# A change to a kernel

A Trainium2 kernel in raw Bass. Each change is traced through the code before it is run; then its result is given, and at the end why.

## The inputs

From the reference program:

~~~python
D_MODEL = 2048
BATCH = 1
SEQ = 256
DEPTH = 1
HEAD_DIM = 64
NSA_HEADS = 16
NSA_KV_HEADS = 2
NSA_HPG = NSA_HEADS // NSA_KV_HEADS
CMP_LEN = 32
CMP_STRIDE = 16
CMP_HIDDEN = 128
SLC_BLOCK = 64
N_SELECT = 16
NSA_WINDOW = 512
FORCE_BONUS = 1e4
SWA_HEADS = 16
SWA_KV_HEADS = 2
SWA_HPG = SWA_HEADS // SWA_KV_HEADS
SWA_WINDOW = 128
REL_BUCKETS = 32
REL_EXACT = 16
REL_MAX_DIST = 2048
PEER_HEADS = 8
PEER_NKEYS = 128
PEER_EXPERTS = PEER_NKEYS * PEER_NKEYS
PEER_QDIM = 256
PEER_TOPK = 16
PEER_CHUNK = 128
Q_BLOCK = 128
NEG = -1e30
RMS_EPS = 1e-6
NSA_Q_W = NSA_HEADS * HEAD_DIM
NSA_KV_W = NSA_KV_HEADS * HEAD_DIM
NSA_GATE_W = NSA_HEADS * 3
SWA_Q_W = SWA_HEADS * HEAD_DIM
SWA_KV_W = SWA_KV_HEADS * HEAD_DIM
MIX_WIDTH = NSA_Q_W + SWA_Q_W
PROJ_SPLITS = (NSA_Q_W, NSA_KV_W, NSA_KV_W, NSA_KV_W, NSA_KV_W, NSA_KV_W, NSA_KV_W, NSA_GATE_W, SWA_Q_W, SWA_KV_W, SWA_KV_W)
PROJ_WIDTH = sum(PROJ_SPLITS)
SLC_OFFSETS = (-1, 0, 1, 2, 3)
MIX_WIDTH_2 = D_MODEL
EPS = 1e-6
def setup_inputs(seed=0):
    out = dict(first_inputs(seed))
    for name, value in second_inputs(seed + 1).items():
        if name != "x":
            out[name + "_2"] = value
    return out
def setup_inputs(seed=0):
    import zlib
    import numpy as np
    out = dict(_drawn_inputs(seed))
    spreads = {}
    factors = {'attn_norm': 5.153,
     'cmp_pos_k': 8.0,
     'sinks': 4.802,
     'ffn_norm': 6.681,
     'norm1_w_2': 2.882,
     'q_norm_w_2': 8.0,
     'k_norm_w_2': 8.0,
     'ssm_conv_b_2': 3.158,
     'ssm_norm_w_2': 4.712,
     'norm2_w_2': 4.253,
     'ffn_conv_b_2': 4.591,
     'd_skip_2': 29.767}
    for name, (base, spread) in spreads.items():
        noise = np.random.default_rng([zlib.crc32(name.encode()), seed]).standard_normal(out[name].shape)
        drawn = base * np.exp(spread * noise) if base else spread * noise
        out[name] = jnp.asarray(drawn.astype(out[name].dtype))
    for name, factor in factors.items():
        out[name] = (out[name] * factor).astype(out[name].dtype)
    return out
~~~

## The kernel

This version passes the check below. Parts that the changes do not touch are left out, as marked.

~~~python
import math
from contextlib import ExitStack
import numpy as np
import concourse.bass as bass
from concourse import mybir
P = 128
T = 256
TT = T // P
D = 2048
KT = D // P
TILE = 2048
RAW = 2
HALF = TILE // 2
SPLIT = 4
LOOKAHEAD = 3
QUAD = 8
N = 512
# ... lines 18 to 20 left out
HEADS = 16
DH = 64
GROUP_HEADS = 8
CMP_LEN, CMP_STRIDE, CMP_HIDDEN = 32, 16, 128
# ... lines 25 to 32 left out
PEER_HEADS, PEER_KEYS, TOPK = 8, 128, 16
# ... lines 34 to 46 left out
FF_GROUPS = 22
EXPERT_QUADS = EXPERT_TILES // 4
CHOICE_QUADS = 12
PICK_ROWS = 4
GATE_QUADS = 16
# ... lines 52 to 61 stand in the diff
U32 = mybir.dt.uint32
ALU = mybir.AluOpType
ACT = mybir.ActivationFunctionType
AX = mybir.AxisListType
def build(nc, ins, out):
    ctx = ExitStack()
    with ctx:
        def sb(name, shape, dt=F32):
            return ctx.enter_context(nc.sbuf_tensor(name, shape, dt))
        def sem(name):
            return ctx.enter_context(nc.semaphore(name))
# ... lines 73 to 77 left out
        act_both = sb("act_both", [P, KT, 2, T], F32R)
        act_high, act_low = act_both[:, :, 0, :], act_both[:, :, 1, :]
# ... lines 80 to 85 left out
        bank = ctx.enter_context(nc.psum_tensor("bank", [P, 8, N], F32))
# ... lines 87 to 92 left out
        token_scale = sb("token_scale", [P, T])
# ... lines 94 to 119 left out
        q1 = r1.take(16 * T, "p (c t) -> p c t", c=16)
# ... lines 121 to 149 left out
        bias_swa = r1_cmp.take(HEADS * T, "p (h y) -> p h y", y=T)
# ... lines 151 to 170 left out
        part = r2.take(2 * TT * PEER_HEADS * TOPK, "p (s r) -> p s r", s=2)
# ... lines 172 to 213 left out
        logits2, probs_t2, _, negmax2, expsum2 = attention_buffers(r4)
# ... lines 215 to 271 left out
        swa_bias_landed = [sem(f"swa_bias_landed{n}") for n in range(2)]
# ... lines 273 to 280 left out
        half_used = [sem(f"half_used{b}") for b in range(SPLIT)]
        pair_copied = [sem(f"pair_copied{b}") for b in range(2)]
# ... lines 283 to 316 left out
        picked_turned = sem("picked_turned")
        picked_copied = sem("picked_copied")
        first_ready = [sem(f"first_ready{c}") for c in range(SLOTS)]
        onehots_ready = [sem(f"onehots_ready{c}") for c in range(SLOTS)]
        first_high_ready = [sem(f"first_high_ready{c}") for c in range(SLOTS)]
# ... lines 322 to 327 stand in the diff
        gelu_done = sem("gelu_done")
        hidden_stored = [sem(f"hidden_stored{b}") for b in range(2)]
        mix_landed = [sem(f"mix_landed{b}") for b in range(2)]
        weighed_ready = sem("weighed_ready")
        weighed_high_ready = sem("weighed_high_ready")
# ... lines 333 to 372 left out
        PRIMED = 1
# ... lines 374 to 383 left out
        def half(name, p, quad=0):
            q, p = quad + (quads[name] + p // QUAD), p % QUAD
            return p % SPLIT, p // 2 % RAW, p % 2, 2 * q + p // 4
# ... lines 387 to 390 left out
        def pair(name, g):
            return (groups[name] + g) % 2, (groups[name] + g) // 2
        DOWN_TILES = FF_TILES // 4
        DOWN_HALVES = 2 * DOWN_TILES
        DOWN_USES = [6, 6, 5, 5]
        DOWN_LOADS = [6, 5]
        def up_results(j, first):
            if first:
                b, _ = pair("w_up_2_t", j)
                return bank[:, 2 * b:2 * b + 2, :].rearrange("p b (q t) -> p (b q) t", t=T)
            return bank[:, 4 * j:4 * j + 4, 0:T]
        def wait_pairs(eng, name):
            n = next(n for which, _, n in STREAM if which == name)
            for g in (n - 2, n - 1):
                b, used = pair(name, g)
                eng.wait_ge(pair_copied[b], 2 * (used + 1) + PRIMED)
        def row(ap, n):
            return ap.unsqueeze(len(ap.shape)).to_broadcast([*ap.shape, n])
        def copies(ap, n, at=1):
            shape = list(ap.shape)
            return ap.unsqueeze(at).to_broadcast([*shape[:at], n, *shape[at:]])
        class Steps:
# ... lines 413 to 419 left out
            def link(self, instruction):
                self.note(instruction)
                self.settle()
        units1 = []
        for n in range(UNITS):
            double, j, g = n // (2 * SET), n % (2 * SET) // 2, n % 2
            swa = double >= NSA_UNITS // (2 * SET)
            part_no, branch = (double - 4, 2) if swa else (double // 2, double % 2)
            c, part_of = SET * part_no + j, slice(DH * g, DH * g + DH)
# ... lines 429 to 439 stand in the diff
                  for h in range(HEADS2)]
        FRONT = 24
        SCAN_PE = {name: n + 1 for n, name in enumerate(["x 0", "x 1", "products", "sums 0", "out 0", "sums 1", "out 1", "carried"])}
        SCAN_DVE = {name: n + 1 for n, name in enumerate(
            ["x 0", "x 1", "triangle 0", "products", "decay 0", "triangle 1", "rest", "out 0", "decay 1", "state", "out 1"])}
        best_found = []
        block = ctx.enter_context(nc.Block())
        @block.sync
        def _(sp):
# ... lines 449 to 512 left out
            for g in range(4):
                b, used = pair(name, g)
                sp.wait_ge(pair_copied[b], 2 * (used + 1) + PRIMED)
# ... lines 516 to 519 left out
        def _(pe):
            prime(pe, [*half_used, *gates_done])
            def mm(out_, lhs_t, rhs, start=True, stop=True):
                return pe.matmul(out_, lhs_t, rhs, start=start, stop=stop, skip_group_check=True)
# ... lines 524 to 529 left out
            def take(h):
                b, _, _, used = h
                pe.wait_ge(low_ready[b], used + 1 + PRIMED)
                return [ap[:, :].rearrange("p (k n) -> p k n", k=2) for ap in (high[b], low[b])]
            def take_flat(h):
                b, _, _, used = h
                pe.wait_ge(low_ready[b], used + 1 + PRIMED)
                return high[b], low[b]
            def product(b, halves, lhs, stationary_weights, between=lambda p: None, before=lambda p: None, k0=0, after=lambda k: None):
                every = slice(None)
                for p, h in enumerate(halves):
                    before(p)
                    w = take(h)
                    for k in range(2):
                        kt = k0 + 2 * p + k
                        first, last = p == 0 and k == 0, p == len(halves) - 1 and k == 1
                        if stationary_weights:
                            for n in range(stationary_weights):
                                m = mm3(bank[:, 2 * b + n // 2, T * (n % 2):T * (n % 2) + T],
                                        parts(w, every, k, slice(P * n, P * n + P)), parts(lhs, every, kt, every),
                                        start=first and n % 2 == 0, stop=last)
                        else:
                            for t in range(TT):
                                m = mm3(bank[:, 2 * b + t, :], parts(lhs, every, kt, slice(P * t, P * t + P)),
                                        parts(w, every, k, every), start=first, stop=last)
                        if k:
                            m.then_inc(half_used[h[0]], 1)
                        after(2 * p + k)
                    between(p)
            def product_group(name, g, i=0, stationary_weights=4, between=lambda p: None, before=lambda p: None):
                b, used = pair(name, g)
                pe.wait_ge(pair_copied[b], i * 2 + 2 * used + PRIMED)
                product(b, [half(name, p, i * 2 + g) for p in range(QUAD)], (act_high, act_low), stationary_weights, between, before)
            def wait_copied(name, g):
                b, used = pair(name, g)
                pe.wait_ge(pair_copied[b], 2 * (used + 1) + PRIMED)
# ... lines 566 to 571 left out
            def first_hooks(n, src):
# ... lines 573 to 575 left out
                def between(p):
                    if p < 2:
                        for b in (4 + 2 * p, 5 + 2 * p):
                            turn_block(n, src, b)
                return between, before
            def turn_block(n, src, b):
# ... lines 582 to 584 left out
                elif n in (2, 6) and i == 0:
                    wait_copied("w_out_t" if n == 2 else "w_out_2_t", 4 + quarter)
# ... lines 587 to 611 left out
            def scores2(n):
# ... lines 613 to 615 left out
                mm(bank[:, 4 + n % 2, T:T + P], u["q"][:, 0:P], u["k"][:, 0:P]).then_inc(scores_done, 1)
# ... lines 617 to 623 left out
            def mix2(n):
# ... lines 625 to 632 left out
                mm(bank[:, 7, at:at + DH2], pt[:, T:T + P], u["v"][0]).then_inc(mixed, 1)
# ... lines 634 to 665 left out
            def scan_step(step):
# ... lines 667 to 727 left out
                elif step in (66, 71):
                    g = step // 71
                    pe.wait_ge(ssm_scaled, 2 * g + 2)
                    pe.wait_ge(turned_parts, PARTS0[5] + 4)
                    for i in range(TT):
                        for j in range(4):
# ... lines 734 to 740 stand in the diff
                        m = mm(bank[:, 2 + u["g"], at:at + keys], u["q"][:, tokens], u["k"][:, 0:keys])
                    if n in CMP_SCORES_WITH and at == 0:
                        cmp_scores(CMP_SCORES_WITH[n])
                m.then_inc(scores_done, 2)
            def attention_turn(n):
# ... lines 746 to 758 left out
            def attention_mix(n):
# ... lines 760 to 764 left out
                for g in range(2):
                    mm(chunk_at(j, g, P), units1[n + g]["v"][1], probs_t1[:, g, T:T + P], start=fresh, stop=False)
                for g in range(2):
                    m = mm(chunk_at(j, g), units1[n + g]["v"][0], probs_t1[:, g, 0:T], start=False, stop=u["swa"])
                m.then_inc(mixed, 2)
                if u["branch"] == 1 and j >= 2:
                    pe.wait_ge(cmp_copied, u["part"] + 1)
                    for c in (2 * j - 4, 2 * j - 3):
                        for g in range(2):
                            m = mm(chunk_at(c, g), cmp_v[:, SET * g + c, :], cmp_probs_t[:, u["part"], :], start=False)
# ... lines 775 to 781 stand in the diff
                if slot - 6 in pair_at:
                    attention_turn(pair_at[slot - 6])
                if slot in pair_at:
                    attention_scores(pair_at[slot])
                if slot - 7 in pair_at:
                    attention_mix(pair_at[slot - 7])
            def cmp_scores(part):
                for i in range(TT):
                    for h in range(SET):
                        at = bank[:, 2 + i, 3 * P:N].rearrange("p (g h c) -> p g h c", g=2, c=CMP_PAD)[:, :, h, :]
                        mm(at, q1[:, SET * part + h, P * i:P * i + P], cmp_k[:, :, :])
            def compress(p):
# ... lines 794 to 807 left out
                elif p == 5:
# ... lines 809 to 812 left out
                    mm(bank[:, 5, 0:DH], cmp_hid8[:, :, :, :].rearrange("p g h c -> p (g h c)"), cmp_w2[:, 1, :]).then_inc(cmp_pe, 1)
            def out_group(g, after=lambda k: None, name="w_out_t", lhs=(act_high, act_low), k0=None, between=lambda p: None,
                          before=lambda p: None):
                b, used = pair(name, g)
                pe.wait_ge(pair_copied[b], 2 * used + PRIMED)
                product(b, [half(name, QUAD // 2 * g + p) for p in range(QUAD // 2)], lhs, 0,
                        k0=QUAD * (g // 4) if k0 is None else k0, after=after, between=between, before=before)
# ... lines 820 to 829 left out
            def distance_table():
                pe.wait_ge(tables_landed, 16 * len(TABLES))
                mm(bank[0:2 * HEADS, 2, 0:3 * P], buckets[0:BUCKETS + 2, 0:2 * HEADS], onehot_rev[0:BUCKETS + 2, :]).then_inc(tables_done, 1)
# ... lines 833 to 859 left out
            pe.wait_ge(pair_copied[b], 2 * used + PRIMED)
            pe.wait_ge(tables_copied, 2)
            every = slice(None)
            acts = (act_high, act_low)
            for p in range(QUAD):
                h = half("w_in_t", p, 1)
                w = take(h)
                for k in range(2):
                    kt, first, last = 2 * p + k, p == 0 and k == 0, p == QUAD - 1 and k == 1
                    mm3(bank[:, 4, 0:T], parts(w, every, k, slice(0, P)), parts(acts, every, kt, every), first, last)
                    for t in range(TT):
                        m = mm3(bank[:, 2 * b + t, 0:3 * P], parts(acts, every, kt, slice(P * t, P * t + P)),
                                parts(w, every, k, slice(P, N)), first, last)
# ... lines 873 to 893 stand in the diff
            for g in range(4, 8):
                out_group(g, between=lambda p: turn_column(2, PEER_SCALE, p, g - 5))
            def subkey_scores(g):
                b, used = pair("peer_wq_t", g)
                pe.wait_ge(subkeys_landed, 16)
                pe.wait_ge(pair_copied[b], 2 * (used + 1) + PRIMED)
# ... lines 900 to 906 left out
            for g in range(4):
                if g == 0:
                    product_group("peer_wq_t", g, 0, 4, lambda p: turn_column(2, PEER_SCALE, p, 3), wait_columns(2))
                else:
                    product_group("peer_wq_t", g, between=lambda p: subkey_scores(g - 1) if p == 0 else None)
            def expert_hidden(n, j):
                if j % 2 == 0 and not (isinstance(n, int) and n == 0):
                    pe.wait_ge(hidden_summed, 2 * n + (j // 2 - 1 + PRIMED))
                for p in (2 * j, 2 * j + 1):
                    h = half("experts_u_t", p, n)
                    w_high, w_low = take_flat(h)
                    for k in range(KT // 2):
                        kt, block = KT // 2 * (p % 2) + k, slice(P * k, P * k + P)
                        if isinstance(n, int) and n == 0 and j == 0 and k % 2 == 0:
                            pe.wait_ge(resplit_done, kt // 2 + 1)
                        mm(bank[:, j, :], w_high[:, block], act_both[:, kt, :, :].rearrange("p s t -> p (s t)"),
                           start=kt == 0, stop=False)
                    for k in range(KT // 2):
                        kt, block = KT // 2 * (p % 2) + k, slice(P * k, P * k + P)
                        m = mm(bank[:, j, T:], w_low[:, block], act_high[:, kt, :], start=False, stop=kt == KT - 1)
                    m.then_inc(half_used[h[0]], 1)
# ... lines 928 to 936 left out
            def expert_mix(n, j, start=False, stop=False):
                for p in (2 * j, 2 * j + 1):
# ... lines 939 to 952 left out
                    m.then_inc(half_used[h[0]], 1)
            wait_copied("peer_wq_t", 2)
            for j in range(4):
                if j == 2:
                    wait_copied("peer_wq_t", 3)
# ... lines 958 to 1000 left out
            for g in range(3, 11):
# ... lines 1002 to 1004 left out
                pe.wait_ge(pair_copied[b], 2 * used + PRIMED)
                product(b, [half("w_in_2_t", p, g) for p in range(QUAD)], acts, 0,
                        between=lambda p: scan_step(8 * (g - 3) + p),
                        after=lambda k: attention2_slot(KT * (g - 8) + k) if g >= 8 else None)
# ... lines 1009 to 1015 left out
            def up_product(j, i=0):
                b, used = pair("w_up_2_t", j)
                pe.wait_ge(pair_copied[b], i * 2 + 2 * used + PRIMED)
                for p in range(QUAD):
                    h = half("w_up_2_t", p, i * 2 + j)
                    w_high, w_low = take(h)
# ... lines 1022 to 1029 left out
                    m.then_inc(half_used[h[0]], 1)
# ... lines 1031 to 1035 left out
            def down_product(g, i=0, before=lambda p: None):
                b, used = pair("w_down_2_t", g)
                pe.wait_ge(pair_copied[b], i * 2 + 2 * used + PRIMED)
# ... lines 1039 to 1045 left out
        def _(dve):
            prime(dve, [*low_ready, *pair_copied, weighed_ready, *hidden_ready, hidden_summed])
            steps = Steps(dve, dve_step)
            link, note, settle = steps.link, steps.note, steps.settle
# ... lines 1050 to 1100 left out
            def split_o1(*pairs_):
                for n in pairs_:
                    two = slice(2 * n, 2 * n + 2)
                    dve.wait_ge(turned_high, PARTS0[1] + n + 1)
                    dve.tensor_tensor(act_low[:, two, :], o1[:, two, :], as_f32(act_high[:, two, :]), ALU.subtract).then_inc(turned_parts, 1)
            def group_done(name, g, i=0, between=lambda p: None):
                for p in range(QUAD):
                    split_low(half(name, p + LOOKAHEAD, i * 2 + g))
                    between(p)
                b, _, _, used = half(name, QUAD - 1, i * 2 + g)
                dve.wait_ge(half_used[b], used + 1 + PRIMED)
                return pair(name, g)[0]
# ... lines 1113 to 1151 left out
            def attention_logits(n):
# ... lines 1153 to 1156 left out
                if n in (0, NSA_UNITS // 2):
                    dve.wait_ge(bias_landed[2 * n // NSA_UNITS], 16 * BIAS_PIECES)
                if n in (NSA_UNITS, NSA_UNITS + 2 * SET):
                    dve.wait_ge(swa_bias_landed[(n - NSA_UNITS) // (2 * SET)], 16 * BIAS_PIECES)
# ... lines 1161 to 1166 left out
                last = dve.scalar_tensor_tensor(at[:, :, T + 1:T + 1 + P], scores_[:, :, T:T + P], DH ** -0.5,
# ... lines 1168 to 1186 left out
                    link(dve.tensor_tensor(sums, sums, gate1[:, :, heads, 1 + u["branch"]], ALU.mult))
# ... lines 1188 to 1197 left out
            def cmp_logits_done(part):
                settle()
                link(dve.tensor_reduce(cmp_stat[:, part, 0, :], cmp_rows(part), AX.X, ALU.max))
                dve.tensor_tensor(cmp_rows(part), cmp_rows(part), row(cmp_stat[:, part, 0, :], CMP_PAD), ALU.subtract).then_inc(cmp_shifted, 1)
            def cmp_probs_done(part):
                total, shares = cmp_stat[:, part, 1, :], cmp_stat[:, part, 2, :]
                dve.wait_ge(cmp_act, 3 + part)
# ... lines 1205 to 1211 left out
                dve.tensor_tensor(cmp_logits[:, part, :, :, :, :].rearrange("p i g h c -> p i (g h) c"),
                                  cmp_logits[:, part, :, :, :, :].rearrange("p i g h c -> p i (g h) c"),
                                  copies(valid_c, GROUP_HEADS, at=2), ALU.mult).then_inc(cmp_dve, 1)
            def attention_slot(slot):
                if slot in pair_at:
                    attention_logits(pair_at[slot])
                if slot % 16 == 5 and slot < 32:
                    cmp_logits_done(slot // 16)
                elif slot % 16 == 9 and slot < 32:
                    cmp_probs_done(slot // 16)
                if slot - 3 in pair_at:
                    scale_probs(pair_at[slot - 3])
            def cmp_heads(p):
                if p == 4:
                    dve.wait_ge(cmp_act, 2)
                    dve.tensor_copy(cmp_hid8, copies(cmp_hid[:, :, 1, :], SET, at=2)).then_inc(cmp_dve, 1)
                elif p == 7:
                    dve.wait_ge(cmp_pe, 3)
                    dve.tensor_tensor(cmp_v, copies(bank[:, 5, 0:DH], 2 * SET), row(block_of, DH), ALU.mult)
                    for g in range(2):
                        part_of = slice(DH * g, DH * g + DH)
                        m = dve.tensor_copy(cmp_k[part_of, g, :], bank[part_of, 4, 0:CMP_PAD])
                    m.then_inc(cmp_dve, 1)
            def x_gain(q):
                c, two = 4 * q, slice(4 * q, 4 * q + 4)
                dve.wait_ge(turned, TT * (q + 1))
                dve.tensor_tensor(act_whole[:, two, :].rearrange("p c (i t) -> p i c t", i=TT),
                                  bank[:, 4 + 2 * (q % 2):6 + 2 * (q % 2), :].rearrange("p i (c t) -> p i c t", c=4),
                                  copies(row(gains[:, 0, c:c + 4], P), TT), ALU.mult).then_inc(turned_read, TT)
            def x_low(q):
                two = slice(4 * q, 4 * q + 4)
                dve.wait_ge(turned_high, TT * (q + 1))
                dve.tensor_tensor(act_low[:, two, :], act_whole[:, two, :], as_f32(act_high[:, two, :]), ALU.subtract).then_inc(turned_parts, TT)
# ... lines 1245 to 1254 left out
            for q in range(1, X_QUARTERS):
# ... lines 1256 to 1259 left out
                if q == 1:
                    dve.wait_ge(tables_done, 1)
                    dve.tensor_copy(by_distance[0:2 * HEADS, :], bank[0:2 * HEADS, 2, 0:3 * P]).then_inc(tables_copied, 1)
# ... lines 1263 to 1276 left out
            hb, _, _, done = half("w_in_t", QUAD - 1)
            dve.wait_ge(half_used[hb], done + 1 + PRIMED)
# ... lines 1279 to 1281 left out
            for k in range(2):
                dve.tensor_tensor(k1[:, 2 * k:2 * k + 2, :], bank[:, 2 * b + k, :].rearrange("p (c t) -> p c t", c=2),
                                  copies(token_scale[:, :], 2), ALU.mult).then_inc(pair_copied[b], 1)
# ... lines 1285 to 1288 left out
            for t in range(TT):
                dve.tensor_scalar(v1[:, t, :], bank[:, 2 * b + t, 0:3 * P], stat[:, 2 + t:3 + t], None, ALU.mult).then_inc(pair_copied[b], 1)
            link(dve.tensor_tensor(k1[:, 4, :], bank[:, 4, 0:T], token_scale[:, :], ALU.mult))
            dve.wait_ge(stage1_landed, STAGE1_DMAS)
            for v in range(2):
                src = k1[:, 3 + v, :]
                blocks = bass.AP(tensor=src.tensor, offset=src.offset,
                                 ap=[list(src.ap[0]), [1, CMP_LEN], [CMP_STRIDE, N_CMP]])
                for g in range(2):
                    part_of = slice(DH * g, DH * g + DH)
# ... lines 1299 to 1335 stand in the diff
                b, used = pair("w_out_t", g)
                hb, _, _, done = half("w_out_t", QUAD // 2 * (g + 1) - 1)
                dve.wait_ge(half_used[hb], done + 1 + PRIMED)
# ... lines 1339 to 1346 stand in the diff
                for _ in range(n):
                    if given[0] % 4 == 3 and given[0] > 4:
                        sum_hidden(0, given[0] // 4 - 1)
                    split_low(half("experts_u_t", given[0]))
                    given[0] += 1
            def sum_hidden(n, j):
                at = hidden[:, j % 2, :].rearrange("p (e t) -> p e t", e=2)
                dve.wait_ge(hidden_first, 2 * n + (j + 1))
                dve.tensor_tensor(at, at, bank[:, 2 * (j % 2):2 * (j % 2) + 2, T:], ALU.add).then_inc(hidden_summed, 1)
# ... lines 1356 to 1380 left out
            def resplit_scale(p):
                b, _, _, used = half("peer_wq_t", p, 3)
                dve.wait_ge(half_used[b], used + 1 + PRIMED)
# ... lines 1384 to 1395 left out
            for g in range(4):
# ... lines 1397 to 1403 left out
                for k in range(2):
                    dve.tensor_copy(peer_q[:, 4 * g + 2 * k:4 * g + 2 * k + 2, :].rearrange("p c t -> p (c t)"),
                                    bank[:, 2 * b + k, :]).then_inc(pair_copied[b], 1)
# ... lines 1407 to 1486 left out
            def sum_gates(q, n, j):
# ... lines 1488 to 1490 left out
                dve.tensor_tensor(at, at, gate_parts(c)[:, 1], ALU.add).then_inc(gates_copied[c], 1)
# ... lines 1492 to 1513 left out
                    split_tile_low("experts_u_t", n + (CHOICE_QUADS + GATE_QUADS), j)
# ... lines 1515 to 1530 left out
            def add_mix(*ns):
                for n in ns:
                    t, q = MIX_ORDER[n]
                    b, _, _, used = half("experts_v_t", QUAD * EXPERT_QUADS - 2 + n // 4)
# ... lines 1535 to 1749 left out
            for g in range(11):
# ... lines 1751 to 1760 left out
                hb, _, _, done = half("w_in_2_t", QUAD - 1, g)
# ... lines 1762 to 1773 left out
                if g < 3:
                    dve.wait_ge(pair_copied[b], 2 * (used + 1) + PRIMED)
                if g == 0:
                    dve.wait_ge(narrow_split, 3)
                    dve.tensor_tensor(narrow_w[1][:, 0:KT * SSM_HEADS], dt_w.rearrange("p k n -> p (k n)"),
                                      as_f32(narrow_w[0][:, 0:KT * SSM_HEADS]), ALU.subtract).then_inc(narrow_split, 1)
            for g in range(8):
# ... lines 1781 to 1785 left out
                hb, _, _, done = half("w_out_2_t", QUAD // 2 * (g + 1) - 1)
                dve.wait_ge(half_used[hb], done + 1 + PRIMED)
                for t in range(TT):
                    part_ = resid[:, t, N * (g % 4):N * (g % 4) + N]
                    dve.tensor_tensor(part_, bank[:, 2 * b + t, :], part_, ALU.add).then_inc(pair_copied[b], 1)
            third_column(6, act_whole)
            def scale_up(i, j, first=False):
                b, used = pair("w_up_2_t", j)
                sb_, _, _, used_ = half("w_up_2_t", QUAD - 1, i * 2 + j)
                dve.wait_ge(half_used[sb_], used_ + 1 + PRIMED)
                summed = up_results(j, first)
                if not first:
                    dve.wait_ge(up_halves_copied[j], i + j)
                    dve.tensor_tensor(summed, summed, taps[:, j, :, :], ALU.add).then_inc(up_summed[j], 1)
                    dve.wait_ge(up_summed[j], i + j)
                dve.tensor_tensor(summed, summed, copies(token_scale[:, :], 4), ALU.mult).then_inc(up_scaled[j], 1)
            def conv_step_of(i, j, step, first=False):
# ... lines 1803 to 1805 left out
                if step in (0, 1):
# ... lines 1807 to 1811 left out
                    for q in range(4):
# ... lines 1813 to 1815 left out
                        m.then_inc(conv_step[j] if tap == 1 else conv_done[j] if q < 2 else pair_copied[b], 1)
                elif step == 2:
                    dve.wait_ge(silu_done[j], i + 1)
                    dve.wait_ge(pair_copied[b], 2 * i + 2 * (used + 1) + PRIMED)
# ... lines 1820 to 1825 left out
            def up_group(g, i=0, before=True, first=False):
                for p in range(QUAD):
# ... lines 1828 to 1832 left out
                    elif not before:
                        norm_step(6, 5, act_whole, p)
                        if p == QUAD - 2:
                            dve.wait_ge(scale_spread, UP_SCALE + 1)
                            dve.tensor_copy(token_scale[:, :], bank[:, 4, 0:T]).then_inc(up_scale_taken, 1)
# ... lines 1838 to 1847 left out
            def down_group(b, g, column, last=False):
# ... lines 1849 to 1853 left out
                sb_, _, _, used = down_half(DOWN_HALVES - 1, g)
                dve.wait_ge(half_used[sb_], used + 1 + PRIMED)
                for t in range(TT):
                    part_ = resid[:, t, column]
                    dve.tensor_tensor(part_, bank[:, 2 * b + t, :], part_, ALU.add).then_inc(pair_copied[b], 1)
# ... lines 1859 to 1861 left out
        def _(act):
# ... lines 1863 to 1866 left out
            def split_high(h):
                b, r, which, used = h
                act.wait_ge(raw_landed[r], 16 * used + 16)
                act.wait_ge(half_used[b], used + PRIMED)
                act.activation(high[b][:, :], raw[r][:, HALF * which:HALF * (which + 1)], ACT.Copy
                               ).then_inc(high_ready[b], 1)
            def load_bias(dst, first_head, part_no, piece):
                a = BIAS_COPIES * piece
                at = GROUP_HEADS * part_no
                return act.dma_start(dst[a:a + BIAS_COPIES, at:at + GROUP_HEADS], bass.AP(
                    tensor=bias_copies, offset=P - 1 - a + (first_head + at) * 3 * P,
                    ap=[[BIAS_ROW - 1, BIAS_COPIES], [3 * P, GROUP_HEADS], [1, T]]))
# ... lines 1879 to 1890 left out
            def exps2(n):
                act.wait_ge(logits_ready, 2 * (UNITS + n + 1))
                for at, width, col in ((0, T, UNITS + n), (T + 1, P, n)):
                    part_ = logits2[:, n % 2, at:at + width]
                    act.activation(part_, part_, ACT.Exp, bias=negmax2[:, col:col + 1],
                                   accum_out=expsum2[:, col:col + 1]).then_inc(probs_ready, 1)
            def copy_probs2(n):
                act.wait_ge(probs_turned, UNITS + n + 1)
                if n >= 2:
                    act.wait_ge(mixed, UNITS + n - 1)
# ... lines 1901 to 1908 left out
            def exps1(n):
                act.wait_ge(logits_ready, 2 * (n + 2))
                for u in units1[n:n + 2]:
                    s, at_ = 1 if u["swa"] else 0, logits1[:, (n + u["g"]) % LOGITS1, :]
                    for at, width, col in ((0, T + s, UNITS + u["col"]), (T + 1, P + s, u["col"])):
                        part_ = at_[:, at:at + width]
                        act.activation(part_, part_, ACT.Exp, bias=negmax1[:, col:col + 1],
                                       accum_out=expsum1[:, col:col + 1]).then_inc(probs_ready, 1)
# ... lines 1917 to 1922 left out
                act.activation(probs_t1[:, :, :], bank[:, 4:6, 0:3 * P], ACT.Copy).then_inc(probs_copied, 2)
            def copy_chunks(n):
                if n < 4:
                    act.wait_ge(chunks_done, n + 1)
# ... lines 1927 to 1933 stand in the diff
                if slot - 6 in pair_at:
                    copy_probs1(pair_at[slot - 6])
                if slot in pair_at:
                    exps1(pair_at[slot])
                if slot % 16 == 7 and slot < 32:
                    act.wait_ge(cmp_shifted, slot // 16 + 1)
                    flat = cmp_logits[:, slot // 16, :, :, :, :].rearrange("p i g h c -> p (i g h c)")
                    act.activation(flat, flat, ACT.Exp).then_inc(cmp_act, 1)
# ... lines 1942 to 1946 left out
            def column_squares(name, place, q):
                b, used = pair(name, 4 + q)
                act.wait_ge(pair_copied[b], 2 * (used + 1) + PRIMED)
# ... lines 1950 to 1962 left out
            def split_o1(*pairs_):
                for n in pairs_:
                    two = slice(2 * n, 2 * n + 2)
                    act.wait_ge(chunks_copied, n + 1)
                    act.activation(act_high[:, two, :], o1[:, two, :], ACT.Copy).then_inc(turned_high, 1)
            def x_high(q):
                act.wait_ge(turned_read, TT * (q + 1))
                act.activation(act_high[:, 4 * q:4 * q + 4, :], act_whole[:, 4 * q:4 * q + 4, :], ACT.Copy).then_inc(turned_high, TT)
            x_squares = q1.rearrange("p c t -> p (c t)").rearrange("p (i d) -> p i d", i=TT)
            split_high(half("w_in_t", 0))
            for q in range(X_QUARTERS):
# ... lines 1974 to 1983 left out
                if q == 2:
                    act.wait_ge(tables_copied, 1)
                    act.dma_start(bias_dram[:].rearrange("(h j) -> h j", j=3 * P), by_distance[0:2 * HEADS, :]).then_inc(bias_stored, 16)
# ... lines 1987 to 1994 left out
            for p in range(QUAD):
# ... lines 1996 to 1999 left out
                if p % 2:
                    load_bias(bias_nsa, 0, 0, p // 2).then_inc(bias_landed[0], 16)
            for p in range(QUAD):
                split_high(half("w_in_t", p + LOOKAHEAD, 2))
                if p % 2:
                    load_bias(bias_nsa, 0, 0, QUAD // 2 + p // 2).then_inc(bias_landed[0], 16)
# ... lines 2006 to 2018 left out
                    act.activation(cmp_hid.rearrange("p g v c -> p v g c"), bank[:, 4, 0:2 * CMP_COLUMNS].rearrange(
                        "p (v g c) -> p v g c", v=2, g=2), ACT.Gelu_apprx_tanh).then_inc(cmp_act, 1)
            for g in (3, 4, 5):
                for p in range(QUAD):
# ... lines 2023 to 2049 stand in the diff
                act.wait_ge(resplit_scaled, p + 1)
                act.activation(act_high[:, 2 * p:2 * p + 2, :], act_raw[:, 2 * p:2 * p + 2, :], ACT.Copy).then_inc(resplit_high, 1)
            for g in range(4):
                for p in range(QUAD):
                    split_high(half("peer_wq_t", p + LOOKAHEAD, g))
                    if g == 0:
                        norm_step(2, 1, act_raw, "w_out_t", attention_squares, p)
# ... lines 2057 to 2059 left out
            def first_hidden(n, j):
                b, _, _, used = half("experts_u_t", 4 * j + 3, n)
                act.wait_ge(half_used[b], used + 1 + PRIMED)
# ... lines 2063 to 2077 left out
                split_tile_high("experts_u_t", n, j)
# ... lines 2079 to 2097 left out
                        split_tile_high("experts_u_t", n, j)
# ... lines 2099 to 2196 left out
            def front_step(step):
# ... lines 2198 to 2229 left out
                elif step in (57, 65):
                    g = step // 65
                    b, used = pair("w_in_2_t", 9 + g)
                    act.wait_ge(pair_copied[b], 2 * (used + 1) + PRIMED)
# ... lines 2234 to 2258 left out
            for g in range(11):
# ... lines 2260 to 2268 left out
                if g == 0:
                    act.wait_ge(stage4_landed, STAGE4_DMAS)
                    act.activation(narrow_w[0][:, 0:KT * SSM_HEADS], dt_w.rearrange("p k n -> p (k n)"), ACT.Copy).then_inc(narrow_split, 1)
# ... lines 2272 to 2278 left out
            def copy_halves(i, j):
                hb, _, _, done = half("w_up_2_t", QUAD - 1, i * 2 + j)
                act.wait_ge(half_used[hb], done + 1 + PRIMED)
# ... lines 2282 to 2324 left out
        def _(pool):
# ... lines 2326 to 2331 left out
            for n in range(CMP_W1_PIECES):
                if n:
                    b, _, _, used = half("w_in_t", n - 1)
                    pool.wait_ge(half_used[b], used + 1 + PRIMED)
# ... lines 2336 to 2342 left out
            pool.wait_ge(logits_ready, 2 * NSA_UNITS)
            for i in range(TT):
                pool.dma_start(resid[:, i, :], ins["x"][0, i * P:(i + 1) * P, :]).then_inc(x_back, 16)
            wait_pairs(pool, "w_out_t")
# ... lines 2347 to 2366 left out
def constants():
# ... lines 2368 to 2372 left out
    return {
        "c_ones": np.ones((P, P)), "c_iota": np.tile(p, (P, 1)), "c_triu": upper,
        "c_low_mask": np.where(upper, 0.0, NEG),
        "c_causal": np.where(p[:, None] + P >= np.arange(T)[None, :], 0.0, NEG),
        "c_onehot_rev": one_hot(T - 1 - np.arange(3 * P)), "c_onehot_cmp": one_hot(np.arange(CMP_FIRST, T)),
        "c_block_of": p[:, None] // CMP_PAD == np.arange(GROUP_HEADS)[None, :], "c_valid": valid,
    }
def tiles_of(w, n):
# ... lines 2381 to 2386 stand in the diff
    def in_rows(v):
        return np.broadcast_to(v, (P, v.size))
    w_in = a["w_in"][0]
    at = np.cumsum([0, HEADS * DH, P, P, P, P, P, P, GATES, HEADS * DH, P, P])
    q_a, kc, vc, ks, vs, kw, vw, gate, q_b, k_b, v_b = (w_in[:, x:y] for x, y in zip(at[:-1], at[1:]))
    def by_pairs(q):
        return q.reshape(D, 2, GROUP_HEADS, DH).transpose(0, 2, 1, 3).reshape(D, HEADS * DH)
    w_out = a["w_out"][0].reshape(2, 2, GROUP_HEADS, DH, D).transpose(0, 2, 1, 3, 4).reshape(D, D)
    w_in = np.concatenate([ks, kw, k_b, kc, vc, vs, vw, v_b, by_pairs(q_a), by_pairs(q_b)], axis=1)
    w_in_2 = a["w_in_2"][0]
    w_up = a["w_up_2"][0].reshape(D, 2, FF_GROUPS, 2 * P).transpose(0, 2, 1, 3).reshape(D, -1)
    u = a["peer_u"][0].reshape(EXPERT_TILES, P, KT, P).transpose(0, 3, 2, 1).reshape(EXPERT_TILES, P, TILE)
    rel = np.concatenate([a["rel_bias"], np.full((1, 2 * HEADS), NEG, np.float32),
                          np.concatenate([np.zeros((1, HEADS), np.float32), np.full((1, HEADS), NEG, np.float32)], axis=1)])
    rel = rel.reshape(-1, 2, 2, GROUP_HEADS // SET, SET).transpose(0, 1, 3, 2, 4).reshape(-1, 2 * HEADS)
    def w1(w):
        return np.tile(w[0].reshape(CMP_LEN, DH, CMP_HIDDEN).transpose(1, 0, 2), (2, 1, 1))
# ... lines 2404 to 2410 stand in the diff
            (4 * SSM_W, 4 * SSM_W + XBC_TILES * P), (0, 2 * SSM_W), (2 * SSM_W, 3 * SSM_W), (3 * SSM_W, 4 * SSM_W))], axis=1), N),
        "w_out_2_t": np.concatenate([tiles_of(a["w_out_2"][0][half], N) for half in (slice(0, D // 2), slice(D // 2, D))]),
        "w_up_2_t": tiles_of(w_up, N), "w_down_2_t": tiles_of(a["w_down_2"][0], N),
        "gate_w": gate.reshape(KT, P, GATES).transpose(1, 0, 2),
        "dt_w": w_in_2[:, -SSM_HEADS:].reshape(KT, P, SSM_HEADS).transpose(1, 0, 2),
        "turn_consts": np.concatenate([np.eye(P), np.stack([column(a["attn_norm"]), ones, column(a["ffn_norm"]), column(a["norm1_w_2"]),
                           np.concatenate([np.repeat(a["q_norm_w_2"].T, 8, 1), np.repeat(a["k_norm_w_2"].T, 8, 1)], axis=1),
                           np.concatenate([ones[:, :8], column(a["ssm_norm_w_2"])], axis=1), column(a["norm2_w_2"])], axis=1).reshape(P, -1)], axis=1),
        "conv1": np.concatenate([a["ssm_conv_w_2"][0], a["ssm_conv_b_2"]], axis=0).reshape(5, XBC_TILES, P).transpose(2, 1, 0),
# ... lines 2420 to 2423 left out
        "cmp_pos": np.stack([np.tile(a["cmp_pos_k"][0].T, (2, 1)), np.tile(a["cmp_pos_v"][0].T, (2, 1))], axis=1),
# ... lines 2425 to 2437 left out
~~~

## The check

Each version is built for the chip and then run in the instruction-level simulator with its race detector on. The run must end, and the outputs must be finite and agree with the reference within bounds. A version can fail by a data race, a semaphore race, a deadlock, NaN or inf, wrong values, a read of memory that it has not written, or a refusal by the build. The simulator fills memory that was never written with NaN and refuses most reads of bytes that still belong to an earlier tile.

## Change 1, to the kernel above

~~~diff
--- before.py
+++ after.py
@@ -52,10 +52,9 @@
 UNITS = 3 * HEADS
 SET = 4
 NSA_UNITS = 2 * HEADS
-EARLY_UNITS = NSA_UNITS + 8
 WOVEN = 48
 LOGITS1 = 8
-STREAM = [("w_in_t", 24, 6), ("w_out_t", 16, 8), ("peer_wq_t", 16, 4), ("experts_u_t", 128, 0), ("experts_v_t", 128, 0),
+STREAM = [("w_in_t", 24, 2), ("w_out_t", 16, 8), ("peer_wq_t", 16, 4), ("experts_u_t", 128, 0), ("experts_v_t", 128, 0),
           ("w_in_2_t", 44, 11), ("w_out_2_t", 16, 8), ("w_up_2_t", 88, 22), ("w_down_2_t", 44, 4)]
 F32 = mybir.dt.float32
 F32R = mybir.dt.float32r
@@ -322,6 +321,7 @@
         gates_first = [sem(f"gates_first{c}") for c in range(SLOTS)]
         gates_done = [sem(f"gates_done{c}") for c in range(SLOTS)]
         gates_copied = [sem(f"gates_copied{c}") for c in range(SLOTS)]
+        queries_copied = sem("queries_copied")
         gates_stored = [sem(f"gates_stored{b}") for b in range(2)]
         hidden_first = sem("hidden_first")
         hidden_summed = sem("hidden_summed")
@@ -429,11 +429,11 @@
             units1.append(dict(
                 q=q1[part_of, c + (8 if swa else 0), :], k=k1[part_of, branch, :],
                 v=[v1[:, i, P * branch + DH * g:P * branch + DH * g + DH] for i in range(TT)],
-                h=c, swa=swa, g=g, branch=branch, part=part_no, col=SET * (2 * double + g) + j, j=j,
+                h=c, query=c + (8 if swa else 0), swa=swa, g=g, branch=branch, part=part_no, col=SET * (2 * double + g) + j, j=j,
                 round=double - 2 if swa else double // 2))
         CMP_SCORES_WITH = {4 + 16 * part: part for part in range(2)}
         CMP_PROBS_WITH = {8 + 16 * part: part for part in range(2)}
-        slot_of = [u + (8 if u >= EARLY_UNITS else 0) for u in range(UNITS)]
+        slot_of = [u + (0 if u < 44 else 2 if u < 46 else 4) for u in range(UNITS)]
         pair_at = {slot: u for u, slot in enumerate(slot_of) if u % 2 == 0}
         units2 = [dict(q=qk_t[:, h, :], k=qk_t[:, HEADS2 + h, :], v=[v2[:, i, DH2 * h:DH2 * h + DH2] for i in range(TT)],
                        scale=[stat[:, 24 + 8 * (h // 4) + 4 * i + h % 4:25 + 8 * (h // 4) + 4 * i + h % 4] for i in range(TT)])
@@ -734,7 +734,29 @@
                             at = P * (4 * g + j)
                             m = pe.transpose(bank[:, 4 + 2 * g + i, P * j:P * j + P], x_tok[:, i, at:at + P], ident[:, :])
                         m.then_inc(turned, 1)
+            def queries_product(g, after=lambda slot: None, between=lambda p: None):
+                for p in range(QUAD):
+                    h = half("w_in_t", p, g)
+                    w_high, w_low = take_flat(h)
+                    d = 4 * (g - 2) + p // 2
+                    if p % 2 == 0 and d >= 2:
+                        pe.wait_ge(queries_copied, d - 1)
+                    for k in range(KT // 2):
+                        kt, block = KT // 2 * (p % 2) + k, slice(P * k, P * k + P)
+                        mm(bank[:, d % 2, :], w_high[:, block], act_both[:, kt, :, :].rearrange("p s t -> p (s t)"),
+                           start=kt == 0, stop=False)
+                        if k == 5:
+                            after(2 * p)
+                    for k in range(KT // 2):
+                        kt, block = KT // 2 * (p % 2) + k, slice(P * k, P * k + P)
+                        m = mm(bank[:, d % 2, T:], w_low[:, block], act_high[:, kt, :], start=False, stop=kt == KT - 1)
+                    m.then_inc(half_used[h[0]], 1)
+                    after(2 * p + 1)
+                    between(p)
             def attention_scores(n):
+                pe.wait_ge(queries_copied, units1[n]["query"] + 1)
+                if n in CMP_SCORES_WITH:
+                    pe.wait_ge(queries_copied, SET * (CMP_SCORES_WITH[n] + 1))
                 pe.wait_ge(logits_written, n)
                 for tokens, keys, at in ((slice(P, T), T, 0), (slice(0, P), P, T)):
                     for u in units1[n:n + 2]:
@@ -775,7 +797,7 @@
                     m.then_inc(chunks_done, 1)
             def attention_slot(slot):
                 if slot == 0:
-                    wait_copied("w_in_t", 2)
+                    wait_copied("w_in_t", 1)
                 elif slot == 3:
                     pe.wait_ge(cmp_pe, 3)
                     pe.wait_ge(cmp_dve, 4)
@@ -873,21 +895,16 @@
                 m.then_inc(half_used[h[0]], 1)
             pe.wait_ge(narrow_split, 2)
             narrow_product(7, GATES)
-            wait_copied("w_in_t", 1)
-            product(1, [half("w_in_t", p, 2) for p in range(QUAD)], acts, 4, between=compress)
             wait_copied("w_in_t", 0)
+            queries_product(2, between=compress)
             for g in (3, 4, 5):
-                if g > 3:
-                    wait_copied("w_in_t", g - 1)
-                product(0, [half("w_in_t", p, g) for p in range(QUAD)], acts, 4,
-                        after=lambda k: attention_slot(KT * (g - 3) + k))
-            wait_copied("w_in_t", 5)
-            for slot in range(WOVEN, WOVEN + 3):
-                attention_slot(slot)
-            out_group(0, after=lambda k: attention_slot(WOVEN + 3 + k),
+                queries_product(g, after=lambda k: attention_slot(KT * (g - 3) + k))
+            attention_slot(WOVEN)
+            pe.wait_ge(queries_copied, KT)
+            out_group(0, after=lambda k: attention_slot(WOVEN + 1 + k),
                       before=lambda p: pe.wait_ge(turned_parts, PARTS0[1] + p + 1))
             pe.wait_ge(logits_ready, 2 * UNITS)
-            out_group(1, after=lambda k: attention_slot(WOVEN + 3 + QUAD + k))
+            out_group(1, after=lambda k: attention_slot(WOVEN + 1 + QUAD + k))
             out_group(2)
             out_group(3)
             pe.wait_ge(turned_parts, PARTS0[2])
@@ -1299,37 +1316,34 @@
                     m = dve.tensor_tensor(cmp_in[part_of, v, :, g, 0:N_CMP], blocks[part_of],
                                           row(cmp_pos[part_of, v, :], N_CMP), ALU.add)
             m.then_inc(cmp_dve, 1)
-            def copy_queries(g):
-                b, used = pair("w_in_t", g)
-                hb, _, _, done = half("w_in_t", QUAD - 1, g)
+            def copy_queries(d):
+                hb, _, _, done = half("w_in_t", 2 * (d % 4) + 1, 2 + d // 4)
                 dve.wait_ge(half_used[hb], done + 1 + PRIMED)
-                for k in range(2):
-                    c = 4 * (g - 2) + 2 * k
-                    dve.tensor_tensor(q1[:, c:c + 2, :], bank[:, (2 if g == 2 else 0) + k, :].rearrange("p (c t) -> p c t", c=2),
-                                      copies(token_scale[:, :], 2), ALU.mult).then_inc(pair_copied[b], 1)
+                link(dve.tensor_copy(q1[:, d, :], bank[:, d % 2, 0:T]))
+                link(dve.tensor_tensor(q1[:, d, :], q1[:, d, :], bank[:, d % 2, T:], ALU.add))
+                dve.tensor_tensor(q1[:, d, :], q1[:, d, :], token_scale[:, :], ALU.mult).then_inc(queries_copied, 1)
             dve.wait_ge(consts_landed, CONST_DMAS)
-            group_done("w_in_t", 2, between=cmp_heads)
-            copy_queries(2)
-            for g in (3, 4, 5):
+            for g in (2, 3, 4, 5):
                 for p in range(QUAD):
-                    attention_slot(KT * (g - 3) + 2 * p)
+                    if p % 2 == 0 and (g > 2 or p):
+                        copy_queries(4 * (g - 2) + p // 2 - 1)
+                    if g > 2:
+                        attention_slot(KT * (g - 3) + 2 * p)
                     split_low(half("w_in_t", p + LOOKAHEAD, g))
-                    if p == QUAD - 1:
-                        copy_queries(g)
-                    attention_slot(KT * (g - 3) + 2 * p + 1)
-            split_o1(0, 1)
+                    if g > 2:
+                        attention_slot(KT * (g - 3) + 2 * p + 1)
+                    else:
+                        cmp_heads(p)
+            split_o1(0, 1, 2, 3)
+            copy_queries(KT - 1)
             attention_slot(WOVEN)
-            split_o1(2, 3)
-            attention_slot(WOVEN + 1)
-            split_o1(4, 5)
-            attention_slot(WOVEN + 2)
             for g in range(8):
                 for p in range(QUAD // 2):
                     split_low(half("w_out_t", QUAD // 2 * g + p + LOOKAHEAD))
                     columns_step(2, act_raw, p, g - 5)
                     if g < 2:
-                        attention_slot(WOVEN + 3 + QUAD * g + 2 * p)
-                        attention_slot(WOVEN + 4 + QUAD * g + 2 * p)
+                        attention_slot(WOVEN + 1 + QUAD * g + 2 * p)
+                        attention_slot(WOVEN + 2 + QUAD * g + 2 * p)
                 if g == 0:
                     for i in range(TT):
                         dve.wait_ge(x_back, 16 * TT)
@@ -1339,8 +1353,8 @@
                 for t in range(TT):
                     part_ = resid[:, t, N * (g % 4):N * (g % 4) + N]
                     dve.tensor_tensor(part_, bank[:, 2 * b + t, :], part_, ALU.add).then_inc(pair_copied[b], 1)
-                if g == 1:
-                    split_o1(6, 7)
+                if g in (0, 1):
+                    split_o1(4 + 2 * g, 5 + 2 * g)
             third_column(2, act_raw)
             given = [LOOKAHEAD]
             def advance(n=1):
@@ -1927,7 +1941,7 @@
                 else:
                     act.wait_ge(mixed, NSA_UNITS + 4 * (n - 3))
                 act.activation(o1[:, 2 * n:2 * n + 2, :].rearrange("p c t -> p (c t)"), bank[:, 6 + n % 2, :], ACT.Copy).then_inc(chunks_copied, 1)
-            chunks_at = {20: 0, 22: 1, 36: 2, 38: 3, 42: 4, 46: 5, 58: 6, 62: 7}
+            chunks_at = {20: 0, 22: 1, 36: 2, 38: 3, 42: 4, 46: 5, 50: 6, 58: 7}
             def attention_slot(slot):
                 if slot in chunks_at:
                     copy_chunks(chunks_at[slot])
@@ -2023,27 +2037,30 @@
                     split_high(half("w_in_t", p + LOOKAHEAD, g))
                     if g == 3:
                         load_bias(bias_nsa, 0, 1, p).then_inc(bias_landed[1], 16)
-                    else:
-                        load_bias(bias_swa, HEADS, g - 4, p).then_inc(swa_bias_landed[g - 4], 16)
+                    elif g == 4:
+                        load_bias(bias_swa, HEADS, 0, p).then_inc(swa_bias_landed[0], 16)
+                        if p >= 3:
+                            load_bias(bias_swa, HEADS, 1, p - 3).then_inc(swa_bias_landed[1], 16)
+                    elif p < 3:
+                        load_bias(bias_swa, HEADS, 1, p + 5).then_inc(swa_bias_landed[1], 16)
                     attention_slot(KT * (g - 3) + 2 * p)
                     attention_slot(KT * (g - 3) + 2 * p + 1)
-            hb, _, _, done = half("w_in_t", QUAD - 1, 5)
+            hb, _, _, done = half("w_in_t", QUAD - 2, 5)
             act.wait_ge(half_used[hb], done + 1 + PRIMED)
-            split_o1(0, 1)
+            split_o1(0, 1, 2, 3)
             attention_slot(WOVEN)
-            split_o1(2, 3)
-            attention_slot(WOVEN + 1)
-            split_o1(4, 5)
-            attention_slot(WOVEN + 2)
             for g in range(8):
                 for p in range(QUAD // 2):
                     split_high(half("w_out_t", QUAD // 2 * g + p + LOOKAHEAD))
                     columns_step(2, act_raw, "w_out_t", attention_squares, p, g - 5)
                     if g < 2:
-                        attention_slot(WOVEN + 3 + QUAD * g + 2 * p)
-                        attention_slot(WOVEN + 4 + QUAD * g + 2 * p)
-                if g == 1:
-                    split_o1(6, 7)
+                        attention_slot(WOVEN + 1 + QUAD * g + 2 * p)
+                        attention_slot(WOVEN + 2 + QUAD * g + 2 * p)
+                if g == 0:
+                    hb, _, _, done = half("w_in_t", QUAD - 1, 5)
+                    act.wait_ge(half_used[hb], done + 1 + PRIMED)
+                if g in (0, 1):
+                    split_o1(4 + 2 * g, 5 + 2 * g)
             for b in (4, 5):
                 column_high(2, act_raw, b)
             def resplit_highs(p):
@@ -2381,6 +2398,9 @@
     k, columns = w.shape
     w = w.reshape(k // 512, 4, P, columns // n, n).transpose(3, 0, 2, 1, 4)
     return np.ascontiguousarray(w).reshape(-1, P, 4 * n)
+def columns_of(w):
+    k, columns = w.shape
+    return np.ascontiguousarray(w.reshape(k // P, P, columns // P, P).transpose(2, 1, 0, 3)).reshape(-1, P, k)
 def laid_out(a):
     def column(v):
         return v.reshape(-1, P).T
@@ -2404,7 +2424,7 @@
     ones = np.ones((P, KT), np.float32)
     conv2 = np.concatenate([a["ffn_conv_w_2"][0], a["ffn_conv_b_2"]], axis=0)
     out = {
-        "x": a["x"], "w_in_t": tiles_of(w_in, N), "w_out_t": np.concatenate([tiles_of(w_out[half], N) for half in (slice(0, D // 2), slice(D // 2, D))]),
+        "x": a["x"], "w_in_t": np.concatenate([tiles_of(w_in[:, 0:2 * N], N), columns_of(w_in[:, 2 * N:])]), "w_out_t": np.concatenate([tiles_of(w_out[half], N) for half in (slice(0, D // 2), slice(D // 2, D))]),
         "peer_wq_t": tiles_of(a["peer_wq"][0], N), "experts_u_t": u,
         "experts_v_t": a["peer_v"][0].reshape(EXPERT_TILES, P, TILE),
         "w_in_2_t": tiles_of(np.concatenate([w_in_2[:, at:to] for at, to in (
~~~

### Trace

1. The hunks in order.
 - Constants: `EARLY_UNITS` goes; `STREAM` gives `w_in_t` 2 result groups instead of 6, with its 24 tiles unchanged.
 - A semaphore `queries_copied` is added.
 - Units gain `query`; `slot_of` becomes u, u+2 (44, 45), u+4 (46, 47).
 - PE: `queries_product` writes `bank[:, d % 2, :]`; `attention_scores` gets waits; slot 0 waits group 1.
 - PE main: four query groups, `attention_slot(WOVEN)`, a wait for 16, and out groups shifted to WOVEN + 1.
 - DVE: `copy_queries(d)` per column, a new loop, moved `split_o1`.
 - ACT: `chunks_at` for 6 and 7, earlier `bias_swa` part 1 loads, `split_o1` after half `QUAD - 2`.
 - Host: `columns_of`, and the `w_in_t` concatenation.

2. Host layout. `tiles_of(w_in[:, 0:2 * N], N)` gives 4 × 2 = 8 tiles, the halves of groups 0 and 1. `columns_of` gives [16, P, 2048], each row holding 16 kt blocks of 128 columns. 8 + 16 = 24 tiles. Tile 8 is group 2, halves 0 and 1, so `d = 4 * (g - 2) + p // 2` is 0 for p = 0, 1; group 5 p = 7 gives d = 15. A half is 1024 wide, eight blocks, with kt 0..7 for even p and 8..15 for odd p. The old code put weight slice n in column 4(g-2)+n, the same d.

3. Arithmetic. The first loop multiplies `w_high` by 512 columns of high and low activations. The second adds `w_low` times `act_high` into `T:`. `start=kt == 0` falls only on the first matmul of d and covers the whole bank; the later ones accumulate, as the Trainium skill states for written bits. Slot matmuls fall inside this group, but go to banks 2 to 7. High-high is in 0:T and both corrections are in T:, so `copy_queries`, adding the halves and scaling by `token_scale`, gives the old product. Each DVE instruction has one PSUM input; the first two are `link`ed and the third carries `queries_copied`. The printed DVE code reads `k1`, from the same kind of buffer, directly in `tensor_tensor`; the take that defines its dtype is not fully shown.

4. Can PE overwrite a bank still being read? d = 0 and 1 follow `wait_copied("w_in_t", 0)`, pair_copied[0] >= 3, so group 0 has left banks 0 and 1. For d = 2 the wait is `queries_copied >= 1`, meaning d = 0 copied; for d = 15 it is 14, meaning d = 13. The same bank's previous owner is always d - 2. `out_group(0)` writes banks 0 and 1 only after `queries_copied` reaches 16.

5. Pair numbering. With 2 groups, `pair("w_out_t", 0)` is (0, 1): wait 2 × 1 + 1 = 3, met by group 0's two increments. `pair("w_out_t", 1)` is (1, 1), also 3. Old prior groups numbered 6, also even, so banks do not change downstream; thresholds fall by exactly the four increments removed from each semaphore. The removed `wait_copied("w_in_t", 1)` protected banks 2 and 3; it returns at slot 0, before the first scores. Hidden waits that might name `w_in_t` groups cannot be seen.

6. Are queries copied before scores read them? Slot s runs in `queries_product` while d = 4 + s // 4 is under way. Unit 0 needs query 0 at slot 0 (d = 4). Unit 32 needs query 8 at slot 32 (d = 12). Unit 42 needs query 13 at slot 42 (d = 14). Unit 44, slot 46, needs query 14 with d = 15. Unit 46, slot 50, needs 15, after the wait for 16. Compressed scores at n = 4 need 4 queries, and at n = 20 need 8; d is then 5 and 9.

7. Could those waits form a cycle? DVE at even p first copies d - 1, waiting for PE half p - 1. That half needs slots through 2(p-1), whose DVE parts precede. In group 5, d = 13 is copied at p = 4 before slot 42, and d = 14 at p = 6 before slot 46. PE's d = 15 starts at p = 6, needing only d = 13. In group 2, d = 0 is copied at p = 2, ahead of PE's wait at p = 4; `cmp_heads(4)` follows the copy of d = 1, which needs only half 3. Weight splits run three halves ahead. No printed cycle remains.

8. Early `split_o1(0, 1, 2, 3)` is the sharpest access: ACT writes `act_high` kt 0..7 while PE may still run p = 7 of group 5. It waits for `half("w_in_t", QUAD - 2, 5)`, buffer 2, incremented by the last matmul of p = 6. MATMULs complete in program order, as the Trainium skill says, so every reader of kt 0..7 is done; p = 7 reads kt 8..15. DVE's `act_low` writes follow `turned_high`. Pairs 4 to 7 are split after `half(QUAD - 1, 5)`.

9. DVE puts `split_o1` ahead of `copy_queries(15)`. ACT needs chunks_copied 4, reached at slot 38, and half 6; neither needs query 15. PE `attention_slot(48)` only turns unit 42. `out_group(0)` waits for parts p + 1 up to 4 and uses kt 0..7; groups 1 to 3 reuse them, and groups 4 to 7 wait `PARTS0[2]`.

10. Tail slots: unit 44 is scored at 46, turned at 52, mixed at 53; unit 46 at 50, 56, 57. `chunks_at` 6 at slot 50 waits mixed >= 44, reached by unit 42's mix at slot 49. Chunk 7 at 58 waits 48, reached at 57. Chunk 6 reuses bank 6 from slot 47, chunk 4 having been copied at 42; chunk 7 reuses bank 7 from 53, chunk 5 at 46. Out-group slots cover 49..56 and 57..64. Banks 2 and 3 go to `out_group(1)` after logits_ready reaches 96.

11. `bias_swa` part 1: group 4 p = 3..7 loads pieces 0..4, and group 5 p = 0..2 loads 5..7, eight in all, so DVE's total at n = 40 is met. The loads move earlier, into `r1_cmp`. Its overlaid tenants are not printed, though part 0 already landed there from group 4 p = 0.

12. The banks, counts, slots and layout agree throughout. The riskiest new access is the write of `act_high` during the last query half, closed by the wait on half `QUAD - 2` and the kt split. The remaining doubt rests on unseen tenants and waits. The forecast is a pass.

Verdict before the run: it passes the check (chance of passing: 82 in 100).

### Result

The version passed the check. It also gave the right result on a Trainium2 chip.

## Why change 1 passed

A near version deadlocked:

~~~text
DeadlockException: Deadlock detected!
simulate(): machine quiescent with 48 timeline(s) still parked — deadlock:
  core 0 I-13120: parked on SemWait { wait: SyncWait { sync_type: semaphore, id: 157, ant_name: Some("logits_ready"), wait_mode: sem_ge_imm, wait_value: Some(84), wait_reg: None }, receive_overhead_ns: 8 }
  core 0 I-16688: parked on SemWait { wait: SyncWait { sync_type: semaphore, id: 135, ant_name: Some("pair_copied0"), wait_mode: sem_ge_imm, wait_value: Some(11), wait_reg: None }, receive_overhead_ns: 8 }
[cut]
~~~

From that version to this one:

~~~diff
--- before.py
+++ after.py
@@ -53,5 +53,4 @@
 SET = 4
 NSA_UNITS = 2 * HEADS
-EARLY_UNITS = NSA_UNITS + 8
 WOVEN = 48
 LOGITS1 = 8
@@ -2039,6 +2038,10 @@
                     if g == 3:
                         load_bias(bias_nsa, 0, 1, p).then_inc(bias_landed[1], 16)
-                    else:
-                        load_bias(bias_swa, HEADS, g - 4, p).then_inc(swa_bias_landed[g - 4], 16)
+                    elif g == 4:
+                        load_bias(bias_swa, HEADS, 0, p).then_inc(swa_bias_landed[0], 16)
+                        if p >= 3:
+                            load_bias(bias_swa, HEADS, 1, p - 3).then_inc(swa_bias_landed[1], 16)
+                    elif p < 3:
+                        load_bias(bias_swa, HEADS, 1, p + 5).then_inc(swa_bias_landed[1], 16)
                     attention_slot(KT * (g - 3) + 2 * p)
                     attention_slot(KT * (g - 3) + 2 * p + 1)
~~~

The easiest place to break is the second `bias_swa` load. The new `slot_of` puts unit 40 at slot 40, inside group 5; before the change it sat at slot 48, after group 5. DVE's `attention_logits(40)` waits for `swa_bias_landed[1]` to reach `16 * BIAS_PIECES`, which from the load loops is likely eight pieces.

The near version kept `load_bias(bias_swa, HEADS, g - 4, p)`, so ACT issued one piece per `p` of group 5. Slot 40 is `p` = 4, when only pieces 0 to 4 were issued. ACT then enters `exps1(40)` and waits for `logits_ready` >= 2 * 42 = 84, exactly the message's value. DVE cannot raise it without pieces 5 to 7, which stand behind that wait on ACT. The parked `pair_copied0` >= 11 equals the count for `w_out_t` group 6 and is likely downstream.

Here `if p >= 3` issues pieces 0 to 4 in group 4 and `elif p < 3` issues 5 to 7 by `p` = 2 of group 5, before slot 36. The rule comes from the code: an engine's program-order wait must not precede the DMA issues that the wait depends on.

The trace in hindsight. The forecast was right. Step 11 came nearest to the deciding place: eight pieces, the last by `p` = 2. It counted the total but did not place unit 40 at slot 40 against ACT's own `logits_ready` wait. Step 12 named the `act_high` write as riskiest; step 8's closing of it holds.

Step 3 is false in "Each DVE instruction has one PSUM input": the third takes `q1` and `token_scale`, so it has none. The counts in steps 2, 4 to 7, 9 and 10 stand on recount.

Steps 3 (dtype), 5 (hidden waits), 9 (`PARTS0`) and 11 (tenants of `r1_cmp`) rested on left-out lines. The simulator run and the chip run settle those doubts for the inputs tried.

To carry over. When a change moves work to an earlier slot, list what DVE waits for there and check that ACT issues all of those DMAs before its own wait on DVE's result. Count the pieces issued up to that slot, not only the total.
